# A change to a kernel

A Trainium2 kernel in raw Bass. Each change is traced through the code before it is run; then its result is given, and at the end why.

## The inputs

From the reference program:

~~~python
D_MODEL = 1024
BATCH = 1
SEQ = 512
DEPTH = 2
DEC_BATCH = 8
DEC_SEQ = 4
PAST_LEN = 256
PAGE_SIZE = 128
N_A = DEPTH // 2
N_B = DEPTH - N_A
MEM_TOKENS = 256
MEM_HEADS = 4
MEM_HEAD_DIM = D_MODEL // 16
MEM_WIDTH = MEM_HEADS * MEM_HEAD_DIM
MIX_WIDTH = D_MODEL - MEM_WIDTH
POOL_WINDOWS = (2, 4, 8, 16)
POOL_GROUPS = len(POOL_WINDOWS)
GROUP_WIDTH = MIX_WIDTH // POOL_GROUPS
POOL_HIST = max(POOL_WINDOWS) - 1
DIFF_HEAD_DIM = 64
DIFF_HEADS = MIX_WIDTH // (2 * DIFF_HEAD_DIM)
DIFF_V_DIM = 2 * DIFF_HEAD_DIM
D_FF = 4 * D_MODEL
ROPE_THETA = 10000.0
Q_BLOCK = 128
RMS_EPS = 1e-6
NEG_INF = -1e30
kernel_name = "yoco_pool_diffattn_mem_decoder_step"
~~~

The reference program's inputs, by name, type and shape:

~~~text
x_prompt: float32 [1, 512, 1024]
x_sample: float32 [8, 4, 1024]
state_pool: float32 [1, 8, 15, 768]
cache_mem_k: float32 [2, 8, 256, 4, 64]
cache_mem_v: float32 [2, 8, 256, 4, 64]
cache_k: float32 [20, 128, 6, 2, 64]
cache_v: float32 [20, 128, 6, 128]
page_table: int32 [8, 2]
mem_prompt: float32 [1, 256, 1024]
norm1: float32 [2, 1024]
norm2: float32 [2, 1024]
final_norm: float32 [1024]
kv_norm: float32 [1024]
mem_norm: float32 [1024]
w_in: float32 [2, 1024, 1024]
w_out: float32 [2, 1024, 1024]
w_mem_k: float32 [2, 1024, 256]
w_mem_v: float32 [2, 1024, 256]
w_pool: float32 [1, 4, 192, 192]
pool_scale: float32 [1, 768]
w_k: float32 [1024, 768]
w_v: float32 [1024, 768]
lambda_q1: float32 [1, 64]
lambda_k1: float32 [1, 64]
lambda_q2: float32 [1, 64]
lambda_k2: float32 [1, 64]
subln: float32 [1, 128]
w_mlp1: float32 [2, 1024, 4096]
w_mlp2: float32 [2, 4096, 1024]
~~~

## The kernel

This version passes the check below. Parts that the changes do not touch are left out, as marked.

~~~python
import concourse.bass as bass
from concourse import mybir
from contextlib import ExitStack
import math
import numpy as np
D = 1024
P = 128
KT = D // P
PROMPT, REQS, STEPS = 512, 8, 4
SAMPLE = REQS * STEPS
TOK = PROMPT + SAMPLE
HALF = TOK // 2
SLOTS = 3
SHIFT = 14.0
PAST, PAGE = 256, 128
PAGES = PAST // PAGE
MEM, MEM_PAIRS, HD = 256, 2, 64
MIXT = 6
# ... lines 19 to 22 left out
QT = PROMPT // P
SCALE = 64 ** -0.5
EPS = 1e-6
NEG = -1e30
CLAMP, BIG, BIG_END = 1.6e18, 2.0 ** -68, 2.0 ** -8
SUB = 2.0 ** -8
LAM_INIT = 0.8 - 0.6 * math.exp(-0.3)
U_MEM, U_IN0, U_POOL, U_OUT0, U_MLP0 = 0, 8, 16, 22, 30
U_IN1, U_K, U_V, U_OUT1, U_MLP1 = 94, 102, 108, 114, 122
# ... lines 32 to 37 stand in the diff
POOL_TILES = IN_ORDER[0][2:]
POOL_OUT = [5, 4, 3, 2, 1, 0]
R_MEM, R_IN0, R_MLP0, R_IN1, R_MLP1, R_FINAL = range(6)
G_MEM, G_IN0, G_MLP0, G_IN1, G_KV, G_MLP1, G_FINAL = range(7)
C_GAIN = 0
C_PSCALE = C_GAIN + 7 * KT
# ... lines 44 to 46 left out
GROUP = 40
# ... lines 48 to 50 left out
K_SEL = K_DMASK + 4 * SAMPLE
# ... lines 52 to 72 left out
def build(nc, xT, memT, hist, params, consts, ropes, weights, memK, memV, cacheK, cacheV, pages,
# ... lines 74 to 77 left out
    with ctx:
# ... lines 79 to 83 left out
        def take(n_bytes):
            at = top[0]
            top[0] += (n_bytes + 31) // 32 * 32
            assert top[0] <= end, (top[0], end)
            return at
        def place(name, shape, dt, at):
            return nc.alloc_sbuf_tensor_at(name, shape, dt, offset=at)
        def new(name, shape, dt=F32):
            return place(name, shape, dt, take(4 * math.prod(shape[1:])))
        X = new("residual", [P, KT, TOK])
# ... lines 94 to 100 stand in the diff
        sq_at = take(12 * TOK)
        SQ = place("squares", [P, 2, TOK], F32, sq_at)
        sq_sum = place("squares_sum", [P, TOK], F32, sq_at + 8 * TOK)
        rms = new("inv_rms", [P, TOK])
        rms_mem_at = take(4 * MEM)
        rms_mem = place("inv_rms_mem", [P, MEM], F32, rms_mem_at)
        kv_at = take(2 * 12288)
        k_at = take(4 * HEADS * TOK)
        memKT = new("mem_keys", [P, 2, MEM_PAIRS, MEM])
        memVt = new("mem_values", [P, 2, 2, MEM])
# ... lines 111 to 118 left out
        line = place("pool_line", [P, 2, EXT], F32, k_at)
        window = place("pool_window", [P, 2, EXT], F32, k_at + 8 * EXT)
        kv = place("cache_tiles", [P, 2, 2, 2 * 768], F32, kv_at)
        swap = place("rotated", [P, MIXT, TOK], F32, kv_at)
# ... lines 123 to 128 stand in the diff
        Vn = place("values_new", [SAMPLE, 768], F32, a_at + 4 * KT * TOK)
        O = place("attention_out", [P, 24, P], F32, b_at)
        Qbd = place("query_blocks", [P, HEADS, REQS, 64], F32, b_at + 16384)
        Pr = [[place(f"probs_l0_{s}", [P, 2, MEM], F32, a_at + (KT * s + 6) * 4 * TOK) for s in range(2)],
# ... lines 133 to 136 left out
        ps = ctx.enter_context(nc.psum_tensor("psum", [P, 8, 512], F32))
        ident = con[:, K_IDENT:K_IDENT + P]
        causal = con[:, K_CAUSAL:K_CAUSAL + P]
        def gain(g, k):
            return par[:, C_GAIN + g * KT + k:C_GAIN + g * KT + k + 1]
        epsc, lam_n, gsub, sgn = tiny[:, 0:1], tiny[:, 1:2], tiny[:, 2:3], tiny[:, 3:4]
# ... lines 143 to 151 left out
        NS = MIXT * SAMPLE
        small = [T[:, 2 + i // 2, (i % 2) * NS:(i % 2) * NS + NS] for i in range(4)]
        def sem(name):
            return ctx.enter_context(nc.semaphore(name))
        raw_loaded = [sem(f"raw_loaded{i}") for i in range(RAW)]
        weight_hi, weight_lo = sem("weight_hi"), sem("weight_lo")
        unit_done, unit_out = sem("unit_done"), sem("unit_out")
# ... lines 159 to 162 left out
        sq_ready, sq_summed = sem("sq_ready"), sem("sq_summed")
        norm_hi, norm_lo = sem("norm_hi"), sem("norm_lo")
        norm_mm, root_ready, rms_ready = sem("norm_mm"), sem("root_ready"), sem("rms_ready")
        hid_hi, hid_lo = sem("hid_hi"), sem("hid_lo")
# ... lines 167 to 189 left out
        lam_dot, lam_exp = sem("lam_dot"), sem("lam_exp")
# ... lines 191 to 197 stand in the diff
        act_order, dve_order, pool_order = sem("act_order"), sem("dve_order"), sem("pool_order")
        lo_of = lambda k: slice(k * P, (k + 1) * P)
        class Order:
# ... lines 201 to 207 left out
            def chain(self, ins):
                self.step(ins)
                self.settle()
        def halves(ap):
            return ap.rearrange("p (a b) -> p a b", a=2)
# ... lines 213 to 222 left out
        def unit_cols(u):
# ... lines 224 to 229 stand in the diff
            done = 16 * (n // 2 + 1) if n < 8 else 16 * 4 + 32 * ((n - 8) // 2 + 1)
# ... lines 231 to 253 left out
        def _(sp):
# ... lines 255 to 260 left out
            def load_units(a, b):
                while a < b and (a % RAW or a < RAW):
                    load(a, a < RAW)
                    a += 1
                turns = (b - a) // RAW
                if turns > 1:
                    with sp.Fori(0, turns) as t:
                        for s in range(RAW):
                            u = t * RAW + (a + s)
                            sp.wait_ge(weight_lo, u - RAW + 1)
                            sp.dma_start(raw[:, s, :], weights[u]).then_inc(raw_loaded[s], 16)
                    a += turns * RAW
                while a < b:
                    load(a, False)
                    a += 1
# ... lines 276 to 304 left out
            sp.dma_start(pg[:, :], pages).then_inc(pg_loaded, 16)
            load_units(4, 12)
            sp.dma_start(histb[:, :, :, :], hist).then_inc(hist_loaded, 16)
            sp.wait_ge(norm_lo, KT)
            sp.wait_ge(sq_ready, KT)
# ... lines 310 to 318 stand in the diff
            sp.dma_start(rope[:, :, :], ropes).then_inc(rope_loaded, 16)
            load_units(U_K + 3, U_OUT1 + HL)
            sp.wait_ge(pg_loaded, 16)
# ... lines 322 to 324 left out
            for hf, k0, k1 in Y_STORES:
                sp.wait_ge(y_ready, KT * hf + k1)
                sp.dma_start(o_y[:, k0:k1, half(hf)], Z[:, k0:k1, half(hf)]).then_inc(stored, 16)
# ... lines 328 to 337 stand in the diff
                        ready(k)
                    if mid and q == len(kts) // 2:
                        mid()
                    if late and q == 3 * len(kts) // 4:
                        late()
                    w = lambda r: split[:, j % HL, r, lo_of(k - base_kt)]
                    for wr, ar in ((0, 0), (0, 1), (1, 0)):
                        for hf in range(cols // n):
                            mm = pe.matmul(ps[:, 2 * (j % PS) + hf, 0:n], w(wr), act[:, ar, k, hf * n:(hf + 1) * n],
                                           start=(q == 0 and wr == 0 and ar == 0),
                                           stop=(q == len(kts) - 1 and wr == 1))
                mm.then_inc(unit_done, 1)
            def norm_sum(r, cols=TOK):
                pe.wait_ge(sq_summed, (KT - 1) * (r + 1))
                n = cols // 2 if cols == TOK else cols
                for hf in range(cols // n):
                    mm = pe.matmul(ps[:, 6 + hf, 0:n], ones[:, :], sq_sum[:, hf * n:(hf + 1) * n],
                                   start=True, stop=True)
                mm.then_inc(norm_mm, 1)
# ... lines 357 to 372 left out
            def final_unit(u, j, act):
                pe.wait_ge(weight_lo, u + 1)
                pe.wait_ge(unit_out, u - PS + 1)
                for hf in range(2):
                    for k in range(KT):
# ... lines 378 to 381 left out
                        for wr, ar in ((0, 0), (0, 1), (1, 0)):
                            mm = pe.matmul(ps[:, 2 * (j % PS) + hf, 0:half_cols(hf)], split[:, j % HL, wr, lo_of(k)],
                                           act[:, ar, k, half(hf)], start=(k == 0 and wr == 0 and ar == 0),
                                           stop=(k == KT - 1 and wr == 1))
                    mm.then_inc(half_done, 1)
                final_norm(1)
                final_spread(1)
# ... lines 389 to 405 stand in the diff
            def scores(n):
# ... lines 407 to 452 left out
            def turn(n):
                kind, a, i = ITEMS[n]
                l = int(n >= L0_ITEMS)
                t0 = 6
                pr = probs(n)
                pe.wait_ge(weighted, n + 1)
                if n >= 1:
                    pe.wait_ge(copied, n)
                if kind == "mem":
                    for kt in range(2):
                        for hh in range(2):
                            at = (2 * kt + hh) * P
                            mm = pe.transpose(ps[:, t0, at:at + P], pr[:, hh, lo_of(kt)], ident)
                elif kind == "memdec":
                    for kt in range(2):
                        mm = pe.transpose(ps[:, t0, lo_of(kt)], pr[:, 0, lo_of(kt)], ident)
                elif kind == "diff":
                    for kt in range(i + 1):
                        mm = pe.transpose(ps[:, t0, lo_of(kt)], pr[:, 0, lo_of(kt)], ident)
                else:
                    for kt in range(2):
                        pe.matmul(ps[:, t0, 2 * GROUP * kt:2 * GROUP * (kt + 1)], pr[:, 0, lo_of(kt)], C2[:, n % 2, :],
                                  start=True, stop=True)
                    mm = pe.matmul(ps[0:SAMPLE, t0, 4 * GROUP:6 * GROUP], pr[:, 0, PAST:PAST + SAMPLE], C2[:, n % 2, :],
                                   start=True, stop=True)
                mm.then_inc(turned, 1)
# ... lines 479 to 659 left out
        def _(act):
            own = Order(act, act_order)
            def weight_high(u, s, turn_value, first=False):
                act.wait_ge(raw_loaded[s], turn_value)
                if not first:
                    act.wait_ge(unit_done, u - HL + 1)
                n = unit_cols(u)
                act.activation(split[:, s % HL, 0, 0:n], raw[:, s, 0:n], ACT.Copy).then_inc(weight_hi, 1)
            def high(u):
                if u < N_UNITS:
                    weight_high(u, u % RAW, 16 * (u // RAW + 1), u < HL)
            def norm_high(g, k, src, dst):
                act.activation(dst, src, ACT.Copy, scale=gain(g, k)).then_inc(norm_hi, 1)
            def square(r, k, src, cols):
                if k >= 2 or r:
                    act.wait_ge(sq_summed, (KT - 1) * r + (max(k - 2, 1) if k >= 2 else 0))
                act.activation(SQ[:, k % 2, 0:cols], src, ACT.Square).then_inc(sq_ready, 1)
            def root(r, cols=TOK):
                act.wait_ge(norm_mm, r + 1)
                if r == R_MEM:
# ... lines 680 to 709 stand in the diff
                    high(u + KT + j + HL)
            def items_exp(n):
# ... lines 712 to 718 left out
                for j in range(1 if kind in ("memdec", "decode") else 2):
                    ins = act.activation(pr[:, j, 0:n_keys], sc[:, j, 0:n_keys], ACT.Exp,
# ... lines 721 to 825 left out
            def mixed_high(j):
                o = POOL_OUT[j]
                act.wait_ge(unit_done, U_POOL + j + 1)
                act.activation(halves(B[:, 0, o, :]), unit_psum(j), ACT.Copy,
                               scale=par[:, C_PSCALE + o:C_PSCALE + o + 1]).then_inc(out_hi, 1)
# ... lines 831 to 838 left out
            act.activation(B[:, 0, 6:8, :], Z[:, 6:8, :], ACT.Copy).then_inc(cat_hi, 1)
            for j in range(2, MIXT):
# ... lines 841 to 848 stand in the diff
                    items_exp(L0_ITEMS)
# ... lines 850 to 881 left out
            act.activation(SQ[:, 1, 0:NS].rearrange("p (h t) -> p h t", h=MIXT), Z[:, 0:MIXT, PROMPT:TOK], ACT.Square,
                           scale=BIG).then_inc(squared, 1)
# ... lines 884 to 888 left out
            act.activation(small[0], small[1], ACT.Sqrt, bias=eps_sub, scale=SUB).then_inc(sub_root, 1)
            for h in range(1, HEADS):
                head_high(h)
            act.wait_ge(sub_sample, 1)
# ... lines 893 to 900 stand in the diff
                act.wait_ge(half_added, hf + 1)
                act.activation(SQ[:, (KT - 1) % 2, half(hf)], X[:, KT - 1, half(hf)], ACT.Square).then_inc(sq_ready, 1)
                act.wait_ge(norm_mm, R_FINAL + hf + 1)
                act.activation(half_stats(hf), ps[:, 6 + hf, 0:len(STAT_AT[hf])], ACT.Sqrt, bias=epsc, scale=1.0 / D)\
                   .then_inc(root_ready, 1)
        @block.vector
        def _(dve):
            own = Order(dve, dve_order)
            def weight_rest(u, s, first=False):
                dve.wait_ge(weight_hi, u + 1)
                n = unit_cols(u)
                dve.tensor_tensor(split[:, s % HL, 1, 0:n], raw[:, s, 0:n], split[:, s % HL, 0, 0:n].bitcast(F32),
                                  ALU.subtract).then_inc(weight_lo, 1)
            def rest(u):
                if u < N_UNITS:
                    weight_rest(u, u % RAW)
            def norm_rest(g, k, src, dst):
                dve.wait_ge(norm_hi, KT * g + k + 1)
                dve.scalar_tensor_tensor(out=dst[1], in0=src, scalar=gain(g, k), in1=dst[0].bitcast(F32),
                                         op0=ALU.mult, op1=ALU.subtract).then_inc(norm_lo, 1)
            def pair_of(op, k, cols=TOK):
                return op[:, 0, k, 0:cols], op[:, 1, k, 0:cols]
# ... lines 923 to 954 stand in the diff
                        dve.wait_ge(unit_done, u + (KT + j + 1))
# ... lines 956 to 965 stand in the diff
                    add_residual(u + KT + j, j, j)
                    if g is not None:
                        norm_rest(g, j, X[:, j, :], pair_of(dst, j))
# ... lines 969 to 1173 left out
            for j in range(2, MIXT):
                rest(U_POOL + j + HL)
                mixed_rest(j)
                if j == 3:
# ... lines 1178 to 1184 stand in the diff
            dve.wait_ge(pool_stored, 16)
            for j in range(KT):
# ... lines 1187 to 1238 left out
            for h in range(HEADS):
                if h == 3:
                    dve.wait_ge(mix_hi, 2 * MIXT + 1)
                    dve.scalar_tensor_tensor(out=A[:, 1, 0:MIXT, PROMPT:TOK], in0=zs, scalar=gsub,
                                             in1=A[:, 0, 0:MIXT, PROMPT:TOK].bitcast(F32), op0=ALU.mult,
                                             op1=ALU.subtract).then_inc(mix_lo, 1)
                dve.wait_ge(mix_hi, MIXT + h + 1)
# ... lines 1246 to 1252 stand in the diff
                dve.wait_ge(half_done, hf + 1)
                dve.tensor_tensor(X[:, last, half(hf)], ps[:, 2 * (last % PS) + hf, 0:half_cols(hf)], X[:, last, half(hf)],
                                  ALU.add).then_inc(half_added, 1)
# ... lines 1256 to 1272 left out
            scale_rows(1, 0, KT)
# ... lines 1274 to 1280 stand in the diff
                    pool.wait_ge(sq_ready, KT * r + k + 1)
                    if k >= 2:
# ... lines 1283 to 1301 stand in the diff
                    pool.dma_start(swap[32 * q:32 * q + 32, :, :], dst[32 * (q ^ 1):32 * (q ^ 1) + 32, 0:MIXT, :])\
                        .then_inc(swapped, 16)
            def query_blocks(layer):
                for hh in range(2):
                    lane = slice(64 * hh, 64 * hh + 64)
                    for pr in range(MEM_PAIRS):
                        c = 8 * pr + 4 * hh
                        ins = pool.tensor_copy(QbdM[lane, :, pr, c:c + STEPS],
# ... lines 1310 to 1350 left out
                pool.tensor_copy(histb[:, o, :, :], reqs[:, :, STEPS:STEPS + HIST]).then_inc(window_ready, 1)
            pool.wait_ge(unit_out, U_POOL)
# ... lines 1353 to 1359 stand in the diff
            pool.wait_ge(unit_out, U_K)
            pool.wait_ge(mixed, DEC[3] + 1)
            rotate(q_swapped, Z)
            pool.wait_ge(q_swapped, 64)
            pool.wait_ge(rope_loaded, 16)
            for h in range(HEADS):
                own.step(pool.tensor_tensor(swap[:, h, :], swap[:, h, :], rope[:, 1, :], ALU.mult))
                own.chain(pool.tensor_tensor(Z[:, h, :], Z[:, h, :], rope[:, 0, :], ALU.mult))
                ins = pool.tensor_tensor(Z[:, h, :], Z[:, h, :], swap[:, h, :], ALU.add)
# ... lines 1369 to 1391 left out
            for n, (kind, a, i) in enumerate(ITEMS):
                if kind == "diff":
                    k = QT * a + i
                    pool.wait_ge(drained, n + 1)
                    if k >= 2:
# ... lines 1397 to 1403 stand in the diff
                pool.wait_ge(s, n)
# ... lines 1405 to 1415 left out
        o, rest = divmod(row, 64)
# ... lines 1417 to 1450 left out
    for pair in range(2):
# ... lines 1452 to 1468 left out
    ins = {
        "x": _lanes(tokens), "mem": _lanes(a["mem_prompt"][0]),
        "hist": a["state_pool"][0].transpose(2, 0, 1).reshape(MIXT, P, REQS, HIST).transpose(1, 0, 2, 3),
        "params": params, "consts": _constants(), "angles": _angles(), "weights": weights,
        "mem_k": mem_k, "mem_v": mem_v,
        "page_k": a["cache_k"].transpose(0, 3, 4, 2, 1).reshape(n_pool, P, 768),
# ... lines 1475 to 1491 left out
    ps = got["pool_sample"].transpose(2, 3, 1, 0).reshape(1, REQS, HIST, 768)
# ... lines 1493 to 1498 left out
~~~

## The check

Each version is built for the chip and then run in the instruction-level simulator with its race detector on. The run must end, and the outputs must be finite and agree with the reference within bounds. A version can fail by a data race, a semaphore race, a deadlock, NaN or inf, wrong values, a read of memory that it has not written, or a refusal by the build. The simulator fills memory that was never written with NaN and refuses most reads of bytes that still belong to an earlier tile.

## Change 1, to the kernel above

~~~diff
--- before.py
+++ after.py
@@ -32,6 +32,11 @@
 N_UNITS = 186
 POOL_COLS = 3 * P
 BLOCKS = 4
+PAIRS = KT // 2
+KQ = KT // 2
+SUMS = 6
+BANK_A, BANK_B, BANK_C, BANK_D = range(4)
+UP_BANK = (BANK_A, BANK_C, BANK_B, BANK_D, BANK_A, BANK_C, BANK_D)
 RAW, HL, PS, TS = 4, 2, 2, 4
 IN_ORDER = [[6, 7, 4, 5, 3, 1, 2, 0],
             [6, 7, 0, 1, 2, 3, 4, 5]]
@@ -94,7 +99,8 @@
         a_at, b_at = take(8 * KT * TOK), take(8 * KT * TOK)
         A = place("operand_a", [P, 2, KT, TOK], F32R, a_at)
         B = place("operand_b", [P, 2, KT, TOK], F32R, b_at)
-        Z = new("projected", [P, KT, TOK])
+        z_at = take(4 * KT * TOK)
+        Z = place("projected", [P, KT, TOK], F32, z_at)
         raw = new("weights_raw", [P, RAW, D])
         split = new("weights_split", [P, HL, 2, D], F32R)
         T = new("staging", [P, TS, TOK])
@@ -123,6 +129,15 @@
         rope = place("cos_sin", [P, 2, TOK], F32, kv_at + 4 * MIXT * TOK)
         partial = place("window_partial", [P, 2, EXT], F32, sq_at)
         memX = place("mem_residual", [P, KT, MEM], F32, kv_at)
+        A_raw = place("operand_a_raw", [P, KT, TOK], F32, a_at + 4 * KT * TOK)
+        B_raw = place("operand_b_raw", [P, KT, TOK], F32, b_at + 4 * KT * TOK)
+        mixed_tokens = place("mixed_tokens", [P, 3, 2, KQ, HALF], F32R, kv_at)
+        mixed_raw = place("mixed_tokens_raw", [P, 3, 2, KQ, HALF], F32, kv_at)
+        up_a = place("up_weights_a", [P, 4, 2, D // 2], F32R, z_at)
+        up_b_at = kv_at + 24 * KQ * HALF
+        up_b = place("up_weights_b", [P, 2, 2, D // 2], F32R, up_b_at)
+        std = place("rms_up", [P, TOK], F32, up_b_at + 8 * D)
+        up_part = place("up_partial", [P, 2, 3, HALF], F32, sq_at)
         p_new = place("probs_new", [P, REQS, HEADS * STEPS], F32, rms_mem_at)
         histb = new("pool_history", [P, MIXT, REQS, HIST])
         Vt = place("values", [P, QT, 768], F32, a_at)
@@ -191,7 +206,9 @@
         y_ready = sem("y_ready")
         half_done, half_added, rms_spread = sem("half_done"), sem("half_added"), sem("rms_spread")
         stored = sem("stored")
-        hid_sq = sem("hid_sq")
+        tok_raw, tok_hi, tok_lo = sem("tok_raw"), sem("tok_hi"), sem("tok_lo")
+        up_sum, up_hi, up_lo = sem("up_sum"), sem("up_hi"), sem("up_lo")
+        up_done, up_copied, up_read = sem("up_done"), sem("up_copied"), sem("up_read")
         v_stored, k_stored = sem("v_stored"), sem("k_stored")
         memk_stored, memv_stored = sem("memk_stored"), sem("memv_stored")
         pool_stored, pools_stored = sem("pool_stored"), sem("pools_stored")
@@ -224,6 +241,27 @@
             return POOL_COLS if isinstance(u, int) and U_POOL <= u < U_OUT0 else D
         def unit_psum(j):
             return ps[:, 2 * (j % PS):2 * (j % PS) + 2, 0:HALF]
+        def up_bank(p, bank):
+            return ps[:, 4 * (p % 2) + bank, 0:HALF]
+        def up_split(q):
+            if q < 4:
+                return up_a[:, q]
+            if q < SUMS:
+                return up_b[:, q - 4]
+            return split[:, 1, 0, :].rearrange("p (r c) -> p r c", r=2)
+        def up_source(q, s):
+            s1, s2 = memKT[:, 0].rearrange("p a b -> p (a b)"), memVt[:, 0].rearrange("p a b -> p (a b)")
+            return (raw[:, s, 0:D // 2], s1, s2, raw[:, s + 1, 0:D // 2], raw[:, s, D // 2:D], s2,
+                    raw[:, s + 1, D // 2:D])[q]
+        def up_tokens(h2, q, r, kk):
+            first, second = slice(0, HALF), slice(HALF, TOK)
+            if q in (0, 1):
+                return h2[:, r, kk, first if q == 0 else second]
+            if q in (4, 5):
+                return h2[:, r, KQ + kk, first if q == 4 else second]
+            return mixed_tokens[:, {2: 0, 3: 1, 6: 2}[q], r, kk, :]
+        def raw_turn(i, u):
+            return i * 64 + 16 * (u // RAW + 1)
         chunks = ([("mem", 0, c) for c in range(4)] + [("mem", 1, c) for c in range(4)]
                   + [("page", 0, b) for b in range(REQS)])
         def chunk_ready(eng, loaded, n):
@@ -310,9 +348,10 @@
             load_chunks(DEC[0])
             load_units(12, 16)
             load_chunks(DEC[1])
-            load_units(16, U_OUT0)
+            load_units(16, U_IN1)
+            sp.wait_ge(unit_done, U_IN1 - KT)
             load_chunks(DEC[2])
-            load_units(U_OUT0, U_K)
+            load_units(U_IN1, U_K)
             load_chunks(DEC[3])
             load_units(U_K, U_K + 3)
             sp.wait_ge(mixed, DEC[3] + 1)
@@ -328,10 +367,10 @@
             sp.wait_ge(stored, 16 * len(Y_STORES))
         @block.tensor
         def _(pe):
-            def unit(u, j, act, kts=tuple(range(KT)), cols=TOK, ready=None, base_kt=0, first=False, mid=None, late=None):
+            def unit(u, j, act, kts=tuple(range(KT)), cols=TOK, ready=None, base_kt=0, first=False, mid=None, late=None, held=PS - 1):
                 pe.wait_ge(weight_lo, u + 1)
                 if not first:
-                    pe.wait_ge(unit_out, u - PS + 1)
+                    pe.wait_ge(unit_out, u - held)
                 n = cols // 2 if cols == TOK else cols
                 for q, k in enumerate(kts):
                     if ready:
@@ -389,17 +428,51 @@
             def normed(g):
                 return lambda k: pe.wait_ge(norm_lo, KT * g + k + 1)
             def mlp(u0, h2, hidden, g, r, done, final=False):
+                def up_pair(u, p, pair, first):
+                    if first and p == 1:
+                        pe.wait_ge(root_ready, r + 1)
+                    for q in range(7):
+                        if q < SUMS:
+                            pe.wait_ge(up_lo, SUMS * pair + q + 1)
+                        else:
+                            pe.wait_ge(weight_lo, u + 2)
+                        if q == 0:
+                            pe.wait_ge(unit_out, u - 2 if p else u - 1)
+                        if q == 1 and p == 0:
+                            pe.wait_ge(unit_out, u)
+                        if q == 4:
+                            pe.wait_ge(up_copied, pair + 1)
+                        if q == 5:
+                            pe.wait_ge(up_read, 2 * pair + 1)
+                        if q == 6:
+                            pe.wait_ge(up_read, 2 * pair + 2)
+                        for kk in range(KQ):
+                            if first and p == 0 and q == 0:
+                                pe.wait_ge(norm_lo, KT * g + kk + 1)
+                            if first and p == 0 and q == 2:
+                                pe.wait_ge(tok_lo, KQ * (r == R_MLP1) + kk + 1)
+                            if first and p == 0 and q == 4:
+                                pe.wait_ge(norm_lo, KT * g + KQ + kk + 1)
+                            for wr, ar in ((0, 0), (0, 1), (1, 0)):
+                                mm = pe.matmul(up_bank(p, UP_BANK[q]), up_split(q)[:, wr, lo_of(kk)],
+                                               up_tokens(h2, q, ar, kk),
+                                               start=(kk == 0 and wr == 0 and ar == 0),
+                                               stop=(kk == KQ - 1 and wr == 1))
+                        if q < SUMS:
+                            mm.then_inc(up_done, 1)
+                        else:
+                            mm.then_inc(unit_done, 2)
+                        if first and p == 0 and q == 3:
+                            norm_sum(r)
                 def block_(i, u, first, last=False):
-                    for j in range(KT):
-                        unit(u + j, u0 + j, h2, ready=normed(g) if first and j == 0 else None)
-                        if first and j == 0:
-                            norm_sum(r)
+                    for p in range(PAIRS):
+                        up_pair(u + 2 * p, p, PAIRS * (i + BLOCKS * (r == R_MLP1)) + p, first)
                     for j in range(KT):
                         ready = (lambda k: pe.wait_ge(hid_lo, i * KT + (done + k + 1))) if j == 0 else None
                         if last and j == KT - 1:
                             final_unit(u + (KT + j), u0 + j, hidden)
                         else:
-                            unit(u + (KT + j), u0 + j, hidden, ready=ready)
+                            unit(u + (KT + j), u0 + j, hidden, ready=ready, held=PS if j == 0 else PS - 1)
                 block_(0, u0, True)
                 for i in range(1, BLOCKS):
                     block_(i, u0 + 2 * KT * i, False, final and i == BLOCKS - 1)
@@ -680,30 +753,89 @@
                     act.activation(rms_mem[:, :], ps[:, 6, 0:MEM], ACT.Sqrt, bias=epsc, scale=1.0 / D)\
                         .then_inc(root_ready, 1)
                 else:
-                    act.activation(halves(rms[:, :]), ps[:, 6:8, 0:HALF], ACT.Sqrt, bias=epsc, scale=1.0 / D)\
+                    dst = std if r in (R_MLP0, R_MLP1) else rms
+                    act.activation(halves(dst[:, :]), ps[:, 6:8, 0:HALF], ACT.Sqrt, bias=epsc, scale=1.0 / D)\
                         .then_inc(root_ready, 1)
             def residual_tile(u, o, r, gs):
                 act.wait_ge(unit_out, u + 1)
                 for g, dst in gs:
                     norm_high(g, o, X[:, o, :], dst[:, 0, o, :])
                 square(r, o, X[:, o, :], TOK)
+            def residual_tokens(u, k, r, dst, raw_tokens):
+                act.wait_ge(unit_out, u + 1)
+                square(r, k, X[:, k, :], TOK)
+                act.wait_ge(tok_raw, KT * (r == R_MLP1) + k + 1)
+                if k < KQ:
+                    act.activation(dst[:, 0, k, 0:HALF], T[:, k, 0:HALF], ACT.Copy)
+                    act.activation(dst[:, 0, k, HALF:TOK], raw_tokens[:, k, HALF:TOK], ACT.Copy).then_inc(norm_hi, 1)
+                else:
+                    act.activation(mixed_tokens[:, :, 0, k - KQ, :], mixed_raw[:, :, 1, k - KQ, :], ACT.Copy)\
+                        .then_inc(tok_hi, 1)
+                    act.activation(dst[:, 0, k, :], raw_tokens[:, k, :], ACT.Copy).then_inc(norm_hi, 1)
+            def up_high(u0, i, b, p, q):
+                l = int(u0 == U_MLP1)
+                pair = i * PAIRS + (BLOCKS * PAIRS * l + b * PAIRS + p)
+                u = b * 2 * KT + u0 + 2 * p
+                s = u % RAW
+                if q == 0:
+                    act.wait_ge(raw_loaded[s], raw_turn(i, u))
+                elif q == 6:
+                    act.wait_ge(raw_loaded[s + 1], raw_turn(i, u + 1))
+                elif q != 4:
+                    act.wait_ge(up_sum, pair * 4 + {1: 1, 2: 2, 3: 3, 5: 4}[q])
+                if q == 6:
+                    act.wait_ge(unit_done, i * 2 * KT + u)
+                    act.activation(up_split(q)[:, 0, :], up_source(q, s), ACT.Copy).then_inc(weight_hi, 2)
+                else:
+                    if l or b or p:
+                        act.wait_ge(up_done, pair * SUMS + (q + 1 - SUMS))
+                    act.activation(up_split(q)[:, 0, :], up_source(q, s), ACT.Copy).then_inc(up_hi, 1)
             def mlp(u0, hidden, r, nr, gs):
-                def turn(i, j):
-                    return i * 64 + 16 * ((u0 + j + HL) // RAW + 1)
-                for j in range(KT):
-                    weight_high(u0 + j + HL, (u0 + j + HL) % RAW, turn(0, j))
-                    if j == 0:
-                        root(r)
-                    act.wait_ge(unit_out, u0 + j + 1)
-                    act.activation(hidden[:, 0, j, :], T[:, j % TS, :], ACT.Square).then_inc(hid_hi, 1)
+                h0 = BLOCKS * PAIRS * (u0 == U_MLP1)
+                def down_high(i, b, j):
+                    u = b * 2 * KT + u0 + KT + j
+                    if j:
+                        weight_high(i * 2 * KT + u, u % RAW, raw_turn(i, u))
+                    else:
+                        act.wait_ge(raw_loaded[u % RAW], raw_turn(i, u))
+                        act.wait_ge(unit_done, i * 2 * KT + (u - KT))
+                        act.activation(split[:, 0, 0, :], raw[:, u % RAW, :], ACT.Copy).then_inc(weight_hi, 1)
+                def hidden_high(i, b, j):
+                    act.wait_ge(unit_out, i * 2 * KT + (b * 2 * KT + u0 + j + 1))
+                    act.activation(hidden[:, 0, j, :], T[:, j % TS, :], ACT.Square)
+                    act.activation(T[:, j % TS, :], T[:, j % TS, :], ACT.Square).then_inc(hid_hi, 1)
+                def up_phase(i, b, first=False):
+                    for p in range(PAIRS):
+                        pair = i * PAIRS + (h0 + b * PAIRS + p)
+                        if p:
+                            hidden_high(i, b, 2 * p - 2)
+                        up_high(u0, i, b, p, 6)
+                        if first and p == 0:
+                            act.wait_ge(sq_summed, (KT - 1) * (r + 1))
+                        act.wait_ge(up_done, pair * SUMS + 1)
+                        act.activation(up_part[:, p % 2, 0, :], up_bank(p, BANK_A), ACT.Copy).then_inc(up_copied, 1)
+                        if p < PAIRS - 1:
+                            up_high(u0, i, b, p + 1, 0)
+                        else:
+                            down_high(i, b, 0)
+                        if p:
+                            hidden_high(i, b, 2 * p - 1)
+                        for q in range(1, SUMS if p < PAIRS - 1 else 1):
+                            if first and p == 0 and q == 3:
+                                root(r)
+                            up_high(u0, i, b, p + 1, q)
+                    hidden_high(i, b, KT - 2)
+                    down_high(i, b, 1)
+                    hidden_high(i, b, KT - 1)
+                up_phase(0, 0, True)
                 with act.Fori(0, BLOCKS - 1) as i:
-                    u = i * (2 * KT) + u0
-                    for j in range(KT, 2 * KT):
-                        weight_high(u + (j + HL), (u0 + j + HL) % RAW, turn(i, j))
                     for j in range(KT):
-                        act.wait_ge(unit_out, u + (2 * KT + j + 1))
-                        act.activation(hidden[:, 0, j, :], T[:, j % TS, :], ACT.Square).then_inc(hid_hi, 1)
-                        weight_high(u + (2 * KT + j + HL), (u0 + j + HL) % RAW, turn(i, 2 * KT + j))
+                        if j + HL < KT:
+                            down_high(i, 0, j + HL)
+                        if j >= KT - 3:
+                            up_high(u0, i, 1, 0, 2 * (j - KT + 3))
+                            up_high(u0, i, 1, 0, 2 * (j - KT + 3) + 1)
+                    up_phase(i, 1)
                 u = u0 + (BLOCKS - 1) * 2 * KT
                 for j in range(KT - (nr == R_FINAL)):
                     residual_tile(u + KT + j, j, nr, gs)
@@ -841,8 +973,16 @@
                 high(U_POOL + j + HL)
                 mixed_high(j)
             for j in range(KT):
-                residual_tile(U_OUT0 + j, j, R_MLP0, [(G_MLP0, A)])
-                high(U_OUT0 + j + HL)
+                residual_tokens(U_OUT0 + j, j, R_MLP0, A, A_raw)
+                if j + HL < KT:
+                    high(U_OUT0 + j + HL)
+                if j == 5:
+                    act.wait_ge(pool_stored, 16)
+                    for q in range(2):
+                        up_high(U_MLP0, 0, 0, 0, q)
+                if j == 6:
+                    for q in range(2, SUMS):
+                        up_high(U_MLP0, 0, 0, 0, q)
             mlp(U_MLP0, B, R_MLP0, R_IN1, [(G_IN1, A)])
             for j in range(KT):
                 if j == 2:
@@ -893,8 +1033,17 @@
             act.activation(A[:, 0, 0:MIXT, PROMPT:TOK], Z[:, 0:MIXT, PROMPT:TOK], ACT.Copy, scale=gsub)\
                .then_inc(mix_hi, 1)
             for j in range(KT):
-                residual_tile(U_OUT1 + j, j, R_MLP1, [(G_MLP1, B)])
-                high(U_OUT1 + j + HL)
+                if j == KQ:
+                    act.wait_ge(k_stored, 16)
+                residual_tokens(U_OUT1 + j, j, R_MLP1, B, B_raw)
+                if j + HL < KT:
+                    high(U_OUT1 + j + HL)
+                if j == 5:
+                    for q in range(2):
+                        up_high(U_MLP1, 0, 0, 0, q)
+                if j == 6:
+                    for q in range(2, SUMS):
+                        up_high(U_MLP1, 0, 0, 0, q)
             mlp(U_MLP1, A, R_MLP1, R_FINAL, [])
             act.wait_ge(sq_summed, (KT - 1) * R_FINAL + KT - 3)
             for hf in range(2):
@@ -923,32 +1072,118 @@
             def inverse(r):
                 dve.wait_ge(root_ready, r + 1)
                 t = rms_mem[:, :] if r == R_MEM else rms[:, :]
+                if r in (R_MLP0, R_MLP1):
+                    own.chain(dve.tensor_tensor(t, std[:, :], t, ALU.mult))
                 dve.reciprocal(t, t).then_inc(rms_ready, 1)
             def add_residual(u, j, o):
                 dve.wait_ge(unit_done, u + 1)
                 dve.tensor_tensor(halves(X[:, o, :]), unit_psum(j), halves(X[:, o, :]), ALU.add).then_inc(unit_out, 1)
-            def out_units(u0, g, dst):
-                for j in range(KT):
-                    add_residual(u0 + j, u0 + j, j)
-                    norm_rest(g, j, X[:, j, :], pair_of(dst, j))
-                    rest(u0 + j + HL)
+            def out_units(u0, g, dst, raw_tokens, l):
+                for k in range(KT):
+                    add_residual(u0 + k, u0 + k, k)
+                    dve.wait_ge(unit_out, u0 + k + 1)
+                    at = T[:, k, :] if k < KQ else raw_tokens[:, k, :]
+                    own.chain(dve.scalar_tensor_tensor(out=at, in0=X[:, k, :], scalar=gain(g, k), in1=rms[:, :],
+                                                       op0=ALU.mult, op1=ALU.mult))
+                    if k < KQ:
+                        dve.tensor_tensor(raw_tokens[:, k, HALF:TOK], at[:, HALF:TOK], at[:, 0:HALF], ALU.subtract)\
+                            .then_inc(tok_raw, 1)
+                        rest(u0 + k + HL)
+                        dve.wait_ge(norm_hi, KT * g + k + 1)
+                        dve.tensor_tensor(dst[:, 1, k, 0:HALF], at[:, 0:HALF], dst[:, 0, k, 0:HALF].bitcast(F32),
+                                          ALU.subtract)
+                    else:
+                        kk = k - KQ
+                        if l and k == KQ:
+                            dve.wait_ge(k_stored, 16)
+                        t2, t3, t4 = (mixed_raw[:, c, 1, kk, :] for c in range(3))
+                        own.chain(dve.tensor_tensor(t3, at[:, HALF:TOK], T[:, kk, HALF:TOK], ALU.subtract))
+                        own.chain(dve.tensor_tensor(t2, t3, T[:, kk, 0:HALF], ALU.add))
+                        dve.tensor_tensor(t4, at[:, 0:HALF], t2, ALU.subtract).then_inc(tok_raw, 1)
+                        if k + HL < KT:
+                            rest(u0 + k + HL)
+                        dve.wait_ge(tok_hi, KQ * l + kk + 1)
+                        dve.tensor_tensor(mixed_tokens[:, :, 1, kk, :], mixed_raw[:, :, 1, kk, :],
+                                          mixed_tokens[:, :, 0, kk, :].bitcast(F32), ALU.subtract).then_inc(tok_lo, 1)
+                        dve.wait_ge(norm_hi, KT * g + k + 1)
+                    lanes = slice(HALF if k < KQ else 0, TOK)
+                    dve.tensor_tensor(dst[:, 1, k, lanes], raw_tokens[:, k, lanes], dst[:, 0, k, lanes].bitcast(F32),
+                                      ALU.subtract).then_inc(norm_lo, 1)
+                    if k >= KT - 3:
+                        for q in range(2 * (k - KT + 3), 2 * (k - KT + 3) + 2):
+                            up_rest(U_MLP1 if l else U_MLP0, 0, 0, 0, q)
+            def up_rest(u0, i, b, p, q):
+                pair = i * PAIRS + (BLOCKS * PAIRS * (u0 == U_MLP1) + b * PAIRS + p)
+                u = b * 2 * KT + u0 + 2 * p
+                if q < SUMS:
+                    dve.wait_ge(up_hi, pair * SUMS + (q + 1))
+                else:
+                    dve.wait_ge(weight_hi, i * 2 * KT + (u + 2))
+                at = up_split(q)
+                ins = dve.tensor_tensor(at[:, 1, :], up_source(q, u % RAW), at[:, 0, :].bitcast(F32), ALU.subtract)
+                if q < SUMS:
+                    ins.then_inc(up_lo, 1)
+                else:
+                    ins.then_inc(weight_lo, 2)
             def mlp(u0, r, g, dst):
-                def hidden(u, j, n):
-                    dve.wait_ge(unit_done, u + 1)
-                    dve.wait_ge(hid_lo, n)
-                    dve.scalar_tensor_tensor(out=halves(T[:, j % TS, :]), in0=unit_psum(j), scalar=0.0,
-                                             in1=halves(rms[:, :]), op0=ALU.max, op1=ALU.mult).then_inc(unit_out, 1)
-                n0 = BLOCKS * KT * (u0 == U_MLP1)
-                inverse(r)
-                dve.wait_ge(rms_ready, r + 1)
-                for j in range(KT):
-                    if j < TS:
-                        dve.wait_ge(unit_done, u0 + j + 1)
-                        dve.scalar_tensor_tensor(out=halves(T[:, j % TS, :]), in0=unit_psum(j), scalar=0.0,
-                                                 in1=halves(rms[:, :]), op0=ALU.max, op1=ALU.mult).then_inc(unit_out, 1)
-                    else:
-                        hidden(u0 + j, j, n0 + j - TS + 1)
-                    weight_rest(u0 + j + HL, (u0 + j + HL) % RAW)
+                l = int(u0 == U_MLP1)
+                n0 = BLOCKS * KT * l
+                def down_rest(i, b, j):
+                    u = b * 2 * KT + u0 + KT + j
+                    weight_rest(i * 2 * KT + u, u % RAW)
+                def free(i, b, j):
+                    if b or j >= TS:
+                        dve.wait_ge(hid_lo, i * KT + (n0 + b * KT + j - TS + 1))
+                def up_phase(i, b, first=False):
+                    def second(p):
+                        t = T[:, (2 * p + 1) % TS, :]
+                        dve.wait_ge(unit_done, i * 2 * KT + (b * 2 * KT + u0 + 2 * p + 2))
+                        own.chain(dve.tensor_tensor(t[:, 0:HALF], up_bank(p, BANK_D), up_part[:, p % 2, 1, :], ALU.add))
+                        dve.scalar_tensor_tensor(out=t, in0=t, scalar=0.0, in1=rms[:, :], op0=ALU.max,
+                                                 op1=ALU.mult).then_inc(unit_out, 1)
+                    for p in range(PAIRS):
+                        n = i * PAIRS + (BLOCKS * PAIRS * l + b * PAIRS + p)
+                        more = p < PAIRS - 1
+                        s1, s16, s165 = (up_part[:, p % 2, c, :] for c in range(3))
+                        t1, t2 = T[:, (2 * p) % TS, :], T[:, (2 * p + 1) % TS, :]
+                        if p:
+                            second(p - 1)
+                        up_rest(u0, i, b, p, 6)
+                        if more:
+                            up_rest(u0, i, b, p + 1, 0)
+                            up_rest(u0, i, b, p + 1, 1)
+                        else:
+                            down_rest(i, b, 0)
+                        dve.wait_ge(up_copied, n + 1)
+                        dve.wait_ge(up_done, n * SUMS + 3)
+                        own.chain(dve.tensor_tensor(s16, up_bank(p, BANK_B), s1, ALU.add))
+                        dve.tensor_tensor(s165, up_bank(p, BANK_C), s16, ALU.add).then_inc(up_read, 1)
+                        if more:
+                            up_rest(u0, i, b, p + 1, 2)
+                        free(i, b, 2 * p + 1)
+                        dve.wait_ge(up_read, n * 2 + 1)
+                        dve.wait_ge(up_done, n * SUMS + 4)
+                        dve.tensor_tensor(s16, up_bank(p, BANK_D), s16, ALU.add)
+                        dve.tensor_tensor(t2[:, HALF:TOK], up_bank(p, BANK_D), s165, ALU.add).then_inc(up_read, 1)
+                        if more:
+                            up_rest(u0, i, b, p + 1, 3)
+                        dve.wait_ge(up_done, n * SUMS + 5)
+                        free(i, b, 2 * p)
+                        dve.tensor_tensor(t1[:, 0:HALF], up_bank(p, BANK_A), s1, ALU.add)
+                        if more:
+                            up_rest(u0, i, b, p + 1, 4)
+                        dve.wait_ge(up_done, n * SUMS + 6)
+                        own.chain(dve.tensor_tensor(t1[:, HALF:TOK], up_bank(p, BANK_C), s165, ALU.add))
+                        if first and p == 0:
+                            inverse(r)
+                            dve.wait_ge(rms_ready, r + 1)
+                        dve.scalar_tensor_tensor(out=t1, in0=t1, scalar=0.0, in1=rms[:, :], op0=ALU.max,
+                                                 op1=ALU.mult).then_inc(unit_out, 1)
+                        if more:
+                            up_rest(u0, i, b, p + 1, 5)
+                    second(PAIRS - 1)
+                    down_rest(i, b, 1)
+                up_phase(0, 0, True)
                 with dve.Fori(0, BLOCKS - 1) as i:
                     u = i * (2 * KT) + u0
                     for j in range(KT):
@@ -956,10 +1191,12 @@
                         dve.wait_ge(unit_out, u + (j + 1 - KT))
                         dve.tensor_tensor(halves(X[:, j, :]), unit_psum(j), halves(X[:, j, :]), ALU.add)\
                            .then_inc(unit_out, 1)
-                        weight_rest(u + (KT + j + HL), (u0 + KT + j + HL) % RAW)
-                    for j in range(KT):
-                        hidden(u + (2 * KT + j), j, i * KT + (n0 + KT + j - TS + 1))
-                        weight_rest(u + (2 * KT + j + HL), (u0 + j + HL) % RAW)
+                        if j + HL < KT:
+                            down_rest(i, 0, j + HL)
+                        if j >= KT - 3:
+                            up_rest(u0, i, 1, 0, 2 * (j - KT + 3))
+                            up_rest(u0, i, 1, 0, 2 * (j - KT + 3) + 1)
+                    up_phase(i, 1)
                 u = u0 + (BLOCKS - 1) * 2 * KT
                 for j in range(KT - (u0 == U_MLP1)):
                     dve.wait_ge(unit_out, u + j + 1 - KT)
@@ -1178,7 +1415,7 @@
                     dve.wait_ge(cat_hi, 1)
                     dve.tensor_tensor(B[:, 1, 6:8, :], Z[:, 6:8, :], B[:, 0, 6:8, :].bitcast(F32), ALU.subtract)\
                        .then_inc(cat_lo, 1)
-            out_units(U_OUT0, G_MLP0, A)
+            out_units(U_OUT0, G_MLP0, A, A_raw, 0)
             mlp(U_MLP0, R_MLP0, G_IN1, A)
             inverse(R_IN1)
             dve.wait_ge(rms_ready, R_IN1 + 1)
@@ -1246,7 +1483,7 @@
                 dve.scalar_tensor_tensor(out=A[:, 1, h, 0:PROMPT], in0=ps[:, h, :], scalar=gsub,
                                          in1=A[:, 0, h, 0:PROMPT].bitcast(F32), op0=ALU.mult, op1=ALU.subtract)\
                    .then_inc(mix_lo, 1)
-            out_units(U_OUT1, G_MLP1, B)
+            out_units(U_OUT1, G_MLP1, B, B_raw, 1)
             mlp(U_MLP1, R_MLP1, None, None)
             last = KT - 1
             def add_half(hf):
@@ -1274,7 +1511,7 @@
         @block.gpsimd
         def _(pool):
             own = Order(pool, pool_order)
-            def sum_squares(r, cols=TOK):
+            def sum_squares(r, cols=TOK, after=None):
                 if r:
                     pool.wait_ge(norm_mm, r)
                 for k in range(1, KT - (r == R_FINAL)):
@@ -1283,19 +1520,65 @@
                         pool.wait_ge(sq_summed, (KT - 1) * r + k - 1)
                     a = SQ[:, 0, 0:cols] if k == 1 else sq_sum[:, 0:cols]
                     pool.tensor_tensor(sq_sum[:, 0:cols], a, SQ[:, k % 2, 0:cols], ALU.add).then_inc(sq_summed, 1)
+                    if after:
+                        after(k)
             def hidden_rest(hidden, j, n):
                 pool.wait_ge(hid_hi, n)
-                t = T[:, j % TS, :]
-                sq = SQ[:, j % 2, :]
-                pool.tensor_tensor(sq, t, t, ALU.mult).then_inc(hid_sq, 1)
-                pool.wait_ge(hid_sq, n)
-                pool.tensor_tensor(hidden[:, 1, j, :], sq, hidden[:, 0, j, :].bitcast(F32), ALU.subtract)\
+                pool.tensor_tensor(hidden[:, 1, j, :], T[:, j % TS, :], hidden[:, 0, j, :].bitcast(F32), ALU.subtract)\
                     .then_inc(hid_lo, 1)
+            def up_weights(u0, i, b, p, which):
+                l = int(u0 == U_MLP1)
+                pair = i * PAIRS + (BLOCKS * PAIRS * l + b * PAIRS + p)
+                u = b * 2 * KT + u0 + 2 * p
+                s = u % RAW
+                s1, s2 = up_source(1, s), up_source(2, s)
+                a11, a12 = raw[:, s, 0:D // 2], raw[:, s, D // 2:D]
+                a21, a22 = raw[:, s + 1, 0:D // 2], raw[:, s + 1, D // 2:D]
+                earlier = bool(l or b or p)
+                for n in which:
+                    if n == 0:
+                        pool.wait_ge(raw_loaded[s + 1], raw_turn(i, u + 1))
+                        if earlier:
+                            pool.wait_ge(up_lo, pair * SUMS + (2 - SUMS))
+                        ins = pool.tensor_tensor(s1, a21, a22, ALU.add)
+                    elif n == 1:
+                        pool.wait_ge(raw_loaded[s], raw_turn(i, u))
+                        if earlier:
+                            pool.wait_ge(up_lo, pair * SUMS)
+                        pool.wait_ge(up_sum, pair * 4 + 1)
+                        ins = pool.tensor_tensor(s2, s1, a11, ALU.subtract)
+                    elif n == 2:
+                        pool.wait_ge(up_sum, pair * 4 + 2)
+                        ins = pool.tensor_tensor(a21, a11, a21, ALU.subtract)
+                    else:
+                        pool.wait_ge(up_sum, pair * 4 + 3)
+                        pool.wait_ge(up_lo, pair * SUMS + 3)
+                        ins = pool.tensor_tensor(s2, a12, s2, ALU.subtract)
+                    ins.then_inc(up_sum, 1)
+            def first_up(u0):
+                def after(k):
+                    if k == 4:
+                        up_weights(u0, 0, 0, 0, (0, 1, 2))
+                    if k == 6:
+                        up_weights(u0, 0, 0, 0, (3,))
+                return after
             def mlp(u0, hidden, r):
                 n0 = BLOCKS * KT * (u0 == U_MLP1)
-                with pool.Fori(0, BLOCKS) as i:
-                    for j in range(KT):
-                        hidden_rest(hidden, j, i * KT + (n0 + j + 1))
+                def up_phase(i, b):
+                    for p in range(PAIRS):
+                        if p < PAIRS - 1:
+                            up_weights(u0, i, b, p + 1, (0, 1))
+                        if p:
+                            for j in (2 * p - 2, 2 * p - 1):
+                                hidden_rest(hidden, j, i * KT + (n0 + b * KT + j + 1))
+                        if p < PAIRS - 1:
+                            up_weights(u0, i, b, p + 1, (2, 3))
+                    for j in (KT - 2, KT - 1):
+                        hidden_rest(hidden, j, i * KT + (n0 + b * KT + j + 1))
+                with pool.Fori(0, BLOCKS - 1) as i:
+                    up_phase(i, 0)
+                    up_weights(u0, i, 1, 0, (0, 1, 2, 3))
+                up_phase(0, BLOCKS - 1)
                 sum_squares(r)
             def rotate(swapped, dst):
                 for q in range(4):
@@ -1353,7 +1636,9 @@
             pool.dma_start(o_pool, Z[:, 0:MIXT, PROMPT - HIST:PROMPT]).then_inc(pool_stored, 16)
             pool.wait_ge(window_ready, MIXT)
             pool.dma_start(o_pools, histb[:, :, :, :]).then_inc(pools_stored, 16)
-            sum_squares(R_MLP0)
+            pool.wait_ge(memk_stored, 16)
+            pool.wait_ge(memv_stored, 16)
+            sum_squares(R_MLP0, after=first_up(U_MLP0))
             mlp(U_MLP0, B, R_IN1)
             pool.wait_ge(unit_out, U_IN1 + 2)
             query_blocks(1)
@@ -1397,7 +1682,7 @@
                         pool.wait_ge(squared, k - 1)
                     pool.tensor_scalar(SQ[:, 0, k % 2 * P:k % 2 * P + P], O[:, k, :], CLAMP, -CLAMP, ALU.min, ALU.max)\
                         .then_inc(clamped, 1)
-            sum_squares(R_MLP1)
+            sum_squares(R_MLP1, after=first_up(U_MLP1))
             mlp(U_MLP1, A, R_FINAL)
             for s, n in ((memk_stored, 16), (memv_stored, 16), (pool_stored, 16), (pools_stored, 16),
                          (v_stored, 32), (k_stored, 16)):
~~~

### Trace

1. Hunks in order.
- Constants: `PAIRS`=4, `KQ`=4, `SUMS`=6, `UP_BANK`.
- Buffers: `z_at`; raw views of A and B; `mixed_tokens`, `up_b` and `std` at `kv_at`; `up_a` over Z; `up_part` over `SQ` and `sq_sum`.
- Semaphores: `hid_sq` goes; `tok_*`, `up_*` come.
- Helpers for banks, sources and tokens.
- SP: `load_chunks(DEC[2])` moves behind `unit_done` 86.
- PE: `held`, and `up_pair` with seven products.
- ACT: `std`, `residual_tokens`, `up_high`, a new `mlp`; two call sites.
- DVE: `inverse`, `out_units`, `up_rest`, a new `mlp`; two call sites.
- Pool: `after`, `up_weights`, `hidden_rest`; waits on `memk_stored` and `memv_stored`; two call sites.

2. Sizes. HALF=272. `mixed_tokens` takes 3·2·4·272·4 = 26112 B, which equals `24 * KQ * HALF`. `up_b` takes 8192 B and `std` 2176 B, ending at 36480. The kv and key regions hold 24576+13056 = 37632 with HEADS=6. `up_part` takes 2·3·272·4 = 6528 = 12·TOK. `up_a` takes 16384 B against Z's 17408. All fit.

3. Algebra. With S1=a21+a22, S2=S1-a11, S3=a11-a21, S4=a12-S2, the tokens are T1=B12-B11, T3=B22-B12, T2=T3+B11 and B21-T2. Banks: q0 A (M1), q1 C (S1·T1), q2 B (S2·T2), q3 D (S3·T3), q4 A (a12·B21), q5 C (S4·B22), q6 D (a22·(B21-T2)). DVE forms t1 first = A+M1, t1 second = C+U2+M5, t2 second = D+U2+M5, and t2 first = D+U3. These are Winograd's four blocks, with the sign of the last product already turned. The values agree.

4. Scale. Tokens are multiplied by the old `rms`. `inverse` forms `std*rms` under `own.chain` and then the reciprocal, so the old factor cancels before the square. ReLU permits a positive factor.

5. PSUM reuse inside a pair. q4 overwrites A after `up_copied` pair+1. q5 overwrites C after `up_read` 2·pair+1, attached to the reader of C. q6 overwrites D after 2·pair+2, attached to the second reader of D. DVE reads at `up_done` 6n+3, +4, +5, +6, matching q2 to q5. No bank is shared at once.

6. PSUM across pairs. Pair p waits `unit_out` u-2: for p=2 this is u0+2, both outputs of pair 0. For p=0, q0 needs bank 0, whose last down unit (j=6) is covered by u-1; q1 waits u. Does `held=PS` on down unit 0 admit banks 0 and 1 too early? It asks u0+6, both outputs of pair 2, which held those banks. Besides, PE has already passed pair 3's q5, waiting on an `up_read` issued on DVE behind every bank read of pair 2. DVE is strict FIFO, so this closes. Down units 1, 2, 3 wait u0+8, +9, +10, and that suffices.

7. `norm_sum` writes banks 6 and 7 after pair 0's q3. It waits for every square, hence all out units, and pair 1 waits `root_ready`. `up_part[:,0]` overwrites squares only after `sq_summed` 7(r+1). `up_part[:,1,1]` reaches `sq_sum` only after pair 1's products, which PE issues after `norm_sum`.

8. Split weights. `up_high` q waits for the previous pair's product q: pair 1, q 0 gives `up_done` 1. q6 uses split slot 1 after `unit_done` u. Down 0 uses slot 0 after the prior block's units; down 1 waits u0+8. `weight_hi`, `weight_lo` and `unit_done` each gain 2 per pair, so unit numbering holds.

9. Raw slots. U_MLP0=30 and U_MLP1=122 both give s=2 or 0, so s+1 is at most 3. A reload waits `weight_lo` past the old unit, raised by `up_rest` q6 behind q5 on DVE, itself behind `up_sum` 4. So Pool's reads and the in-place a21 have finished. `raw_turn` adds 64 per 16 units, correct.

10. Pool sums. s1 is rewritten after `up_lo` 6·pair-4 (previous q1), s2 after 6·pair, and s2 again after 6·pair+3 (this q2). Each RAW has its `up_sum` wait. Pair 16 of layer 1 waits 92, 96 and 99, all reached.

11. Deadlock before the first pair. Pool after k=4 waits for unit 31, whose load needs `weight_lo` 28; DVE gives it at k=3. Pool after k=6 waits `up_lo` 3: DVE gives q2 at k=6 from ACT's j=6 q2, before ACT blocks on q5. Pool's fourth sum then frees q5.

12. Deadlock in the phase. DVE at p=0 needs pair 1's q3, which ACT emits after `root`; PE reaches `norm_sum` after q3 without needing that. DVE p=2 `free(5)` needs `hid_lo` 2; Pool at p=1 waits `up_lo` 12, then hidden 0 and 1. p=3 needs 4, from Pool's p=2. In the Fori, ACT emits next-block q0 to q5 without waiting on `unit_out`. Pool's last block uses `up_phase(0, BLOCKS - 1)`, with the sums of pairs 13..15 in layer 0. All advance.

13. Token staging. T[0:4] keeps B11 and B12 until t3 and t2 are chained. ACT reads after `tok_raw`; DVE overwrites raw with low parts only after `norm_hi` or `tok_hi`. PE's `tok_lo` waits cover q2 first, then q3 and q6.

14. Hidden. ACT writes high from T, squares T in place, and raises `hid_hi` on the later op. ACT is FIFO. Pool then reads the square, and DVE reuses T after `hid_lo`. s16 is written unsignalled, but a later `up_read`, then q6 and `unit_done`, order `second`. t1's two halves close with the chain.

15. Aliases. kv: DEC[2] now loads after `unit_done` 86, when the last up unit (85) is finished. Layer 1 keys overlap from 24576; ACT and DVE wait `k_stored` at k=4. Z: ACT waits `pool_stored` before `up_a`. `memKT[:, 0]` and `memVt[:, 0]` are overwritten after their stores. Where those stores are issued, that index 0 is layer 0, and the last reader of `pool_line` are in left-out lines; the printed order suggests early Pool or memory-phase work. SP's new wait needs only weights it has already loaded.

16. Weighing. No fault follows from the printed lines. The riskiest access is the reuse of banks 0 and 1 by down unit 0 under the weaker `held=PS`, closed by its wait for `unit_out` u0+6 and also by `pe.wait_ge(up_read, 2 * pair + 1)` of pair 3. The residual doubt is in aliases whose earlier readers are unprinted. The version should pass.

Verdict before the run: it passes the check (chance of passing: 77 in 100).

### Result

The version failed with a data race.

~~~text
RaceCondition: Single-core race (core 0)
READ(up_partial_84) without proper synchronization with prior op WRITE(up_partial_84) which is DVE instruction #393, but this READ is only synchronized with DVE instructions through #387.
Prior Instruction I-13259 : DVE TensorTensor wait:S[up_done]>=R[DVE_tmp_13218] out=[dt.float32@up_partial_84_set+272:[[1632, 128], [1, 272]]] in=[dt.float32@psum_set+512:[[4096, 128], [1, 272]], dt.float32@up_partial_84_set:[[1632, 128], [1, 272]]] op=AluOpType.add  update:S[dve_order]++1
Current Instruction I-13261 : DVE TensorTensor wait:S[dve_order]>=75 out=[dt.float32@up_partial_84_set+544:[[1632, 128], [1, 272]]] in=[dt.float32@psum_set+1024:[[4096, 128], [1, 272]], dt.float32@up_partial_84_set+272:[[1632, 128], [1, 272]]] op=AluOpType.add  update:S[up_read]++1
~~~

## Trying a fix

The READ of `s16` waits for `dve_order` 75 and is synchronized only through DVE #387, while the `s16` WRITE is #393. That write's wait on `up_done` uses a register, so the pair stands in `up_phase(i, 1)` under `dve.Fori`. The increment repeats each turn, but `own.chain` waits for the constant 75. The first turn reaches it; in the second it already holds, so nothing waits for `s16`. Change 1 set this off by calling `own.chain` in the loop. The two halves of `t1` and `second` share the slip, and chains after the loop are likely undercounted. A repair by a wait on a semaphore that only rises needs a target that moves with `i`. `Order` is unprinted, so a separate semaphore serves: three steps per pair, numbered 3n+1, 3n+2 and 3n+3.

~~~diff
--- before.py
+++ after.py
@@ -210,4 +210,5 @@
         up_sum, up_hi, up_lo = sem("up_sum"), sem("up_hi"), sem("up_lo")
         up_done, up_copied, up_read = sem("up_done"), sem("up_copied"), sem("up_read")
+        up_step = sem("up_step")
         v_stored, k_stored = sem("v_stored"), sem("k_stored")
         memk_stored, memv_stored = sem("memk_stored"), sem("memv_stored")
@@ -1135,9 +1136,14 @@
                     if b or j >= TS:
                         dve.wait_ge(hid_lo, i * KT + (n0 + b * KT + j - TS + 1))
+                def up_settle(ins, count):
+                    ins.then_inc(up_step, 1)
+                    dve.wait_ge(up_step, count)
                 def up_phase(i, b, first=False):
                     def second(p):
+                        n = i * PAIRS + (BLOCKS * PAIRS * l + b * PAIRS + p)
                         t = T[:, (2 * p + 1) % TS, :]
                         dve.wait_ge(unit_done, i * 2 * KT + (b * 2 * KT + u0 + 2 * p + 2))
-                        own.chain(dve.tensor_tensor(t[:, 0:HALF], up_bank(p, BANK_D), up_part[:, p % 2, 1, :], ALU.add))
+                        up_settle(dve.tensor_tensor(t[:, 0:HALF], up_bank(p, BANK_D), up_part[:, p % 2, 1, :], ALU.add),
+                                  n * 3 + 3)
                         dve.scalar_tensor_tensor(out=t, in0=t, scalar=0.0, in1=rms[:, :], op0=ALU.max,
                                                  op1=ALU.mult).then_inc(unit_out, 1)
@@ -1157,5 +1163,5 @@
                         dve.wait_ge(up_copied, n + 1)
                         dve.wait_ge(up_done, n * SUMS + 3)
-                        own.chain(dve.tensor_tensor(s16, up_bank(p, BANK_B), s1, ALU.add))
+                        up_settle(dve.tensor_tensor(s16, up_bank(p, BANK_B), s1, ALU.add), n * 3 + 1)
                         dve.tensor_tensor(s165, up_bank(p, BANK_C), s16, ALU.add).then_inc(up_read, 1)
                         if more:
@@ -1174,5 +1180,5 @@
                             up_rest(u0, i, b, p + 1, 4)
                         dve.wait_ge(up_done, n * SUMS + 6)
-                        own.chain(dve.tensor_tensor(t1[:, HALF:TOK], up_bank(p, BANK_C), s165, ALU.add))
+                        up_settle(dve.tensor_tensor(t1[:, HALF:TOK], up_bank(p, BANK_C), s165, ALU.add), n * 3 + 2)
                         if first and p == 0:
                             inverse(r)
~~~

Each wait now names the increment of the operation just issued: `second` of pair n gives 3n+3 before `s16` of pair n+1 gives 3n+4, and `n` already runs over turns, blocks and both layers, ending at 96. The `dve_order` count no longer moves inside the loop, so later chains hold too. New risks are one more semaphore and a few register expressions. The larger risk is a fault in later turns or in layer 1's aliases that the stop hid. Chance of passing: 80 in 100.

The patched version passed the check.

The run confirms the cause: with `up_step` targets that carry `i`, the check passes; the patched version was not run on a chip. The patch cures the fault. It takes back no part of the change, since each `up_settle` wait stands where an `own.chain` wait stood. That later `dve_order` chains were undercounted rests on the unprinted `Order`, and no hunk was tested alone.

## Why change 1 failed

The rule: where a wait inside a `Fori` body is to order an operation of the same trip, and its semaphore only rises, the wait does so on every trip only if its target grows with the loop variable as fast as the semaphore does. It comes from how the loop is built. `own.chain` takes no `i`, so its target is fixed while the program is built, yet its increments fire again on each trip, 12 per trip: three chains for each of 4 pairs.

Before the change the printed DVE loop held no chain. Each hidden tile was one `scalar_tensor_tensor` straight from PSUM, so no intermediate had to be read back, and its waits were built from `i`.

On a chip: the Trainium skill's VectorE page says its DRAIN does not make a same-engine read-after-write safe. Its measured stale cases are a statistic and a tile's tail, not a full-length read starting at element 0, so harm here is possible but unclear (not run).

The trace in hindsight. Step 14 closed the staging with "t1's two halves close with the chain", and no step asked what `own.chain` waits for on a second trip. Step 5 checked the `up_read` targets but passed over the chained write of `s16` beside them. The trace assumed that a helper sound in straight code is sound under `Fori`. Step 16 then found no fault and placed the residual doubt only in aliases, although the bodies of `step` and `settle`, on which `own.chain` rests, are left out too.

The printed code showed the difference. The other DVE waits in the loop have an `i` term, such as `dve.wait_ge(up_read, n * 2 + 1)` with `n` built from `i * PAIRS`. The removed `hid_sq` was itself a per-operation order semaphore with a target from `i`, used inside Pool's loop. `chain(self, ins)` accepts only the instruction.

Steps 4 and 13 also rest on chains. If `Order` counts each call once, as is likely from the constant target, three trips add 36 increments against 12 counted. The DVE `own.chain` targets after the first loop are then at least 24 behind the semaphore. The patched version moves the loop chains to `up_step`, which mends those as well.

To carry over. When a change puts a call to an ordering helper inside a `Fori` body, check that its wait target grows with the loop variable, unless the semaphore is reset on each trip. Without a reset, a constant target orders only the first trip, and the surplus increments weaken later waits on that semaphore whose targets do not count them.
